# A change to a kernel

A Trainium2 kernel in raw Bass. Each change is traced through the code before it is run; then its result is given, and at the end why.

## The inputs

From the reference program:

~~~python
D_MODEL = 1024
BATCH = 1
SEQ = 1024
DEPTH = 1
DEC_BATCH = 1
DEC_SEQ = 32
PAST_LEN = 256
CHUNK = 64
HEAD_DIM = 64
N_HEADS_FOX = D_MODEL // (2 * HEAD_DIM)
N_HEADS_SWA = D_MODEL // (2 * HEAD_DIM)
N_KV_SWA = 2
GQA_GROUP = N_HEADS_SWA // N_KV_SWA
WINDOW = 128
WIN_CHUNKS = WINDOW // CHUNK
BAND = (WIN_CHUNKS + 1) * CHUNK
Q_BLOCK = 128
NUM_BUCKETS = 32
MAX_DISTANCE = 128
D_FOX = N_HEADS_FOX * HEAD_DIM
D_SWA_Q = N_HEADS_SWA * HEAD_DIM
D_SWA_KV = N_KV_SWA * HEAD_DIM
D_MIX = D_FOX + D_SWA_Q
N_IN = 3 * D_FOX + N_HEADS_FOX + D_SWA_Q + 2 * D_SWA_KV
SPLIT_POINTS = (D_FOX, 2 * D_FOX, 3 * D_FOX, 3 * D_FOX + N_HEADS_FOX,
                3 * D_FOX + N_HEADS_FOX + D_SWA_Q,
                3 * D_FOX + N_HEADS_FOX + D_SWA_Q + D_SWA_KV)
D_FF = -(-8 * D_MODEL // (3 * 256)) * 256
ATTN_SCALE = HEAD_DIM ** -0.5
RMS_EPS = 1e-6
FORGET_BIAS_MEAN = 2.0
NEG_INF = -1e30
kernel_name = "hymba_fox_swa_streaming_step"
_drawn_inputs = setup_inputs
def setup_inputs(seed: int = 0) -> dict:
    key = jax.random.key(seed)
    ks = jax.random.split(key, 20)
    nrm = lambda k, shape, scale: jax.random.normal(k, shape, jnp.float32) * scale
    swa_len = min(WINDOW, PAST_LEN)
    return {
        "x_prompt": nrm(ks[0], (BATCH, SEQ, D_MODEL), 1.0),
        "x_sample": nrm(ks[1], (DEC_BATCH, DEC_SEQ, D_MODEL), 1.0),
        "cache_fox_k": nrm(ks[2], (DEPTH, DEC_BATCH, PAST_LEN, N_HEADS_FOX, HEAD_DIM), 1.0),
        "cache_fox_v": nrm(ks[3], (DEPTH, DEC_BATCH, PAST_LEN, N_HEADS_FOX, HEAD_DIM), 1.0),
        "cache_fox_logf": jax.nn.log_sigmoid(FORGET_BIAS_MEAN + nrm(ks[4], (DEPTH, DEC_BATCH, PAST_LEN, N_HEADS_FOX), 1.0)),
        "cache_swa_k": nrm(ks[5], (DEPTH, DEC_BATCH, swa_len, N_KV_SWA, HEAD_DIM), 1.0),
        "cache_swa_v": nrm(ks[6], (DEPTH, DEC_BATCH, swa_len, N_KV_SWA, HEAD_DIM), 1.0),
        "rel_bias": nrm(ks[7], (NUM_BUCKETS, N_HEADS_SWA), 0.5),
        "g_attn": 1.0 + nrm(ks[8], (DEPTH, D_MODEL), 0.02),
        "w_in": nrm(ks[9], (DEPTH, D_MODEL, N_IN), D_MODEL ** -0.5),
        "b_forget": FORGET_BIAS_MEAN + nrm(ks[10], (DEPTH, N_HEADS_FOX), 0.1),
        "sinks": nrm(ks[11], (DEPTH, N_HEADS_SWA), 0.5),
        "g_out_a": 1.0 + nrm(ks[12], (DEPTH, D_FOX), 0.02),
        "g_out_b": 1.0 + nrm(ks[13], (DEPTH, D_SWA_Q), 0.02),
        "w_out": nrm(ks[14], (DEPTH, D_MIX, D_MODEL), D_MIX ** -0.5),
        "g_ffn": 1.0 + nrm(ks[15], (DEPTH, D_MODEL), 0.02),
        "w_gate": nrm(ks[16], (DEPTH, D_MODEL, D_FF), D_MODEL ** -0.5),
        "w_up": nrm(ks[17], (DEPTH, D_MODEL, D_FF), D_MODEL ** -0.5),
        "w_down": nrm(ks[18], (DEPTH, D_FF, D_MODEL), D_FF ** -0.5),
        "g_final": 1.0 + nrm(ks[19], (D_MODEL,), 0.02),
    }
def setup_inputs(seed=0):
    import zlib
    import numpy as np
    out = dict(_drawn_inputs(seed))
    spreads = {}
    factors = {'sinks': 8.0, 'g_out_a': 5.353, 'g_out_b': 5.293, 'g_ffn': 5.109, 'g_final': 2.833}
    for name, (base, spread) in spreads.items():
        noise = np.random.default_rng([zlib.crc32(name.encode()), seed]).standard_normal(out[name].shape)
        drawn = base * np.exp(spread * noise) if base else spread * noise
        out[name] = __import__('jax').numpy.asarray(drawn.astype(out[name].dtype))
    for name, factor in factors.items():
        out[name] = (out[name] * factor).astype(out[name].dtype)
    return out
~~~

## The kernel

This version passes the check below. Parts that the changes do not touch are left out, as marked.

~~~python
import numpy as np
from contextlib import ExitStack
import concourse.bass as bass
from concourse import mybir
F32 = mybir.dt.float32
F32R = mybir.dt.float32r
BF16 = mybir.dt.bfloat16
ALU = mybir.AluOpType
ACT = mybir.ActivationFunctionType
P = 128
D = 1024
KB = D // P
SEQ = 1024
DEC = 32
TOK = SEQ + DEC
TILES = 9
# ... lines 17 to 34 left out
def rows_of(t):
    return P if t < TILES - 1 else DEC
W_SK, W_SV, W_SQ = 0, 1, 2
def w_fox(i, x):
    return 6 + 3 * i + x
NW = 6 + 3 * PAIRS
SPLIT_F = 0
SPLIT_OUT = 1 + NW
SPLIT_FFN = SPLIT_OUT + KB
WU = [(half, t) for half in range(2) for t in range(TILES)]
NWU = len(WU)
# ... lines 46 to 52 left out
FCH = ((0, 512), (512, 512), (SEQ, DEC))
# ... lines 54 to 63 left out
FU = make_fox()
NFU = len(FU)
NX = PAIRS * NFU
# ... lines 67 to 90 left out
OUT_K = (4, 5, 6, 7, 0, 1, 2, 3)
OUT_AT = tuple(NX - NFU + n for n in (0, 0, 1, 1, 5, 6, 7, 8))
# ... lines 93 to 97 left out
def make_schedule():
# ... lines 99 to 102 left out
    def task(place, kind, *args):
# ... lines 104 to 160 left out
    def turned(place):
        i, kind, t0, count = pending[0]
# ... lines 163 to 183 left out
    for v in range(-LEAD, NX + 2):
# ... lines 185 to 208 left out
        if j == 5 and 0 <= v < NX:
            task(("x", v, 3), "amx", i, 2)
        for i_, at_, part_, a_ in VALUES_AT:
            if at_ == v and part_ == 3:
                task(("x", v, part_), "fv", i_, *a_)
        if v > NX - NFU:
            rows_turned(("x", v, 3), min(v - (NX - NFU), TILES + 1))
        if j == 3 and 0 <= v < NX:
            task(("x", v, 4), "amx", i, 1)
# ... lines 218 to 220 left out
PLAN, TASKS, HELD = make_schedule()
NT = len(TASKS)
T_OF = {(_kind, *_a): _n for _n, (_kind, _a) in enumerate(TASKS)}
BANK_OF, BEFORE = {}, {}
for _k, (_item, _banks) in enumerate(HELD):
# ... lines 226 to 233 stand in the diff
    return sum(kind in BY_DVE for kind, _ in TASKS[:n + 1])
def rows_out(n):
    return sum(kind == "fv" for kind, _ in TASKS[:n + 1])
def bank_free(item):
    waits = []
    for p in BEFORE[item]:
        if p is None:
            continue
        if p[0] == "mw":
            waits.append(("w_ttr", 4 * (p[1] + 1)))
        elif p[0] == "mx":
            waits.append(("x_ttr", 2 * (NSEG * p[1] + p[2] + 1)))
        else:
            kind = TASKS[p[1]][0]
            if kind == "fv":
                waits.append(("fv_out", rows_out(p[1])))
                continue
            if kind in BY_ACT:
                waits.append(("ev_act", act_done(p[1])))
            if kind in BY_DVE:
                waits.append(("ev_dve", dve_done(p[1])))
    return sorted(set(waits))
ALL_ACT, ALL_DVE, ALL_LO = act_done(NT - 1), dve_done(NT - 1), lo_done(3 * NW - 1)
STORES = [n for n, (kind, a) in enumerate(TASKS) if kind in ("sk", "fk", "fv") or (kind == "sv" and a[0] >= 4)]
def plan(*place):
    return PLAN.get(place, [])
# ... lines 260 to 272 left out
def build(nc, x_p, x_s, ck_fox, cv_fox, cl_fox, ck_swa, cv_swa, rel_bias, g_attn, w_in, b_forget, sinks,
# ... lines 274 to 288 left out
    with ExitStack() as ctx:
# ... lines 290 to 298 left out
        (ident, tri, mask_l0, mask_l1, mask_r0, mask_r1, small, lft, negc, minus, clog), at = lay(
            1184,
            ("ident", [P, P], F32), ("tri", [P, P], BF16),
            ("mask_l0", [P, P], BF16), ("mask_l1", [P, P], BF16), ("mask_r0", [P, P], BF16), ("mask_r1", [P, P], BF16),
            ("small", [P, 224], F32), ("lft", [P, TILES, NH], F32), ("negc", [P, 11, NH], F32),
            ("minus", [P, P], F32R), ("clog", [P, 2, NH], F32))
# ... lines 305 to 307 left out
        raw2d = [r[:].rearrange("p k m -> p (k m)") for r in raw]
# ... lines 309 to 317 left out
        (bias, bias_t), spw_at = lay(end, ("bias", [P, NH, 2 * P], F32), ("bias_t", [P, 2, 2, 4, P], F32))
# ... lines 319 to 328 left out
        (vw_hi, vw_lo), end = lay(outs_at + 4 * D, ("vw_hi", [P, 11, 3, HD], F32R), ("vw_lo", [P, 11, 3, HD], F32R))
# ... lines 330 to 333 left out
        (wo_hi, wo_lo), _ = lay(reg1, ("wo_hi", [P, KB, D], F32R), ("wo_lo", [P, KB, D], F32R))
# ... lines 335 to 341 left out
        (kvt, outb0, outb1, cache_k, cache_v), end = lay(
            end, ("kvt", [P, TOK], F32), ("outb0", [P, 4, P], F32), ("outb1", [P, 4, P], F32),
            ("cache_k", [P, 2, P], F32), ("cache_v", [P, 2, P], F32))
        outb = (outb0, outb1)
# ... lines 346 to 403 left out
        gw_col = small[:, 206:206 + KB]
        ssb_col, rtb_col, rib_col = ss_col[:, 9:18], rt_col[:, 9:18], ri_col[:, 9:18]
        ps = ctx.enter_context(nc.psum_tensor("ps", [P, 8, 512], F32))
        def bank(b, n=512):
            return ps[:, b, 0:n]
# ... lines 409 to 415 stand in the diff
            x_s x_e x_pl x_m x_ttr x_tm x_pv x_ot x_den x_og ones
            o_in0 o_in1 o_in2 o_in3 o_in4 o_in5 o_in6 o_in7 o_in8
            ob_in0 ob_in1 b_sq b_ms b_rt b_ri xb_in0 xb_in1 x1_out0 x1_out1 op_mm op_ev
            c_xin0 c_xin1 c_sq1 c_ms1 c_rt1 c_ri1 c_t1 c_hi1 c_lo1 c_op c_h2 c_sq2 c_ms2 c_rt2 c_ri2
            c_xn2 c_t2 c_t3 c_hi3 c_lo3
            waited g_mm g_sg g_mul g_hi g_lo d_mm d_y e_t e_sq e_ms e_rt e_ri e_y st_y0 st_y1""".split()
        S = {n: ctx.enter_context(nc.semaphore(n)) for n in names}
# ... lines 423 to 450 left out
        def _(pe):
# ... lines 452 to 466 left out
            def fill(x, k0, k1):
                w, c = divmod(x, 3)
                if k0 == 0:
                    pe.wait_ge(S["cw_lo"], w + 2)
                    if x >= 2:
                        pe.wait_ge(S["pr_act"], x - 1)
                        pe.wait_ge(S["pr_dve"], lo_done(x - 2))
                mm = project_steps(c, *cw[w % 2], x % 2, k0, k1)
                if k1 == KB:
                    mm.then_inc(S["pr_pe"], 1)
            def task(n):
# ... lines 478 to 492 left out
                elif kind in ("fk", "fv"):
                    i, t0, count = a
# ... lines 495 to 506 left out
                elif kind == "negc":
                    pe.wait_ge(S["f_c"], 3)
                    for blk in range(11):
                        k0, rows = (blk * P, rows_of(blk)) if blk < TILES else (TOK + (blk - 9) * P, P)
# ... lines 511 to 529 left out
                elif kind == "tb":
                    t = a[0] % TILES
                    m = rows_of(t)
                    if a[0] < TILES:
                        src, landed, count = rows_b(t)
# ... lines 535 to 584 left out
            def window_values(u):
# ... lines 586 to 594 left out
                for kv in range(2):
                    out = ps[:, 6 + kv, 0:2 * m]
                    for w in range(WB0[u], WB0[u + 1]):
                        _, rows, vb, _ = window(w)[3]
# ... lines 599 to 601 left out
                    mm.then_inc(S["w_pv"], 1)
            def fox_minima(i, g):
                t, k0, nk, mask, _ = SEGS[g]
                m = rows_of(t)
                pe.wait_ge(S["pr_act"], 3 * w_fox(i, 1) + chunk_of(t) + 1)
                if t == 8:
                    pe.wait_ge(S["ev_act"], act_done(T_OF["fc", i]))
# ... lines 609 to 625 left out
            def fox_scores(v):
                i, j = v // NFU, v % NFU
                c, _, k0, rows, q0, n, masked, first, _ = FU[j]
                q = slice(q0, q0 + n)
                b = 2
                if v == 0:
                    pe.wait_ge(S["w_add"], 2 * WB0[NWU])
                else:
                    pe.wait_ge(S["x_e"], 2 * v)
                if first:
                    pe.wait_ge(S["pr_act"], 3 * w_fox(i, 1) + 3)
                    pe.wait_ge(S["pr_dve"], lo_done(3 * w_fox(i, 1) + 2))
                if c == 2 and first:
                    pe.wait_ge(S["ev_act"], act_done(T_OF["fc", i]))
                    pe.wait_ge(S["ev_dve"], dve_done(T_OF["fc", i]))
                for part, (keys, queries) in enumerate(((k_hi, q_hi), (k_hi, q_lo), (k_lo, q_hi))):
                    for h in range(2):
                        hs = slice(h * HD, (h + 1) * HD)
                        pe.matmul(ps[0:rows, b + h, 0:n], keys[i % 2][hs, k0:k0 + rows], queries[i % 2][hs, q],
                                  start=(part == 0), stop=False)
                if masked:
                    for x in range(2 if rows == P else 1):
                        for h in range(2):
                            hs = slice(h * HD, (h + 1) * HD)
                            pe.matmul(ps[0:rows, b + h, 0:rows], mask_l[x][hs, 0:rows], mask_r[x][hs, 0:rows],
                                      start=False, stop=False)
                if first:
                    pe.wait_ge(S["ev_act"], act_done(T_OF["amx", i, c]))
                for h in range(2):
                    hs = slice(h * HD, (h + 1) * HD)
                    pe.matmul(ps[0:rows, b + h, 0:n], minus[hs, 0:rows], am_x[i % 2][hs, q],
                              start=False, stop=True).then_inc(S["x_s"], 1)
            def fox_values(v):
                i, j = v // NFU, v % NFU
                c, vb, _, rows, q0, n, _, first, last = FU[j]
                at = q0 - FCH[c][0]
# ... lines 662 to 674 stand in the diff
                    vh, vl = (x[0:rows, vb, h:h + 2, :].rearrange("p s d -> p (s d)") for x in (vw_hi, vw_lo))
                    xh, xl = (x[2 * (v % 2) + h][0:rows, 0:n] for x in (ph_x, pl_x))
                    product(ps[:, 6 + h, at:at + n], vh, vl, xh, xl, first, last).then_inc(S["x_pv"], 1)
            def out_steps(t, half, k0, k1):
                m = rows_of(t)
                if k0 == 0:
                    pe.wait_ge(S["ev_dve"], dve_done(T_OF["tb", t]))
                    if t == 0:
                        pe.wait_ge(S["cw_lo"], SPLIT_OUT + 4)
                        pe.wait_ge(S["pr_act"], 3 * NW)
                        pe.wait_ge(S["pr_dve"], ALL_LO)
# ... lines 686 to 688 left out
                for k in range(k0, k1):
                    mm = product(ps[0:m, half, :], m_hi[t % 2][:, k, 0:m], m_lo[t % 2][:, k, 0:m],
                                 wo_hi[:, k, cols], wo_lo[:, k, cols], k == 0, k == 3)
# ... lines 692 to 695 left out
            def forget(c, k0=0, k1=KB):
                if k0 == 0:
                    pe.wait_ge(S["a_lo"], 2 * tiles_of(c))
                    if c == 0:
                        pe.wait_ge(S["cw_lo"], SPLIT_F + 1)
# ... lines 701 to 704 left out
            def items(*place):
                for kind, a in plan(*place):
                    if kind == "fill":
                        fill(*a)
                    elif kind == "task":
                        task(*a)
                    elif kind == "op":
                        out_steps(*a)
                    elif kind == "mw":
                        window_minima(*a)
                    else:
                        fox_minima(*a)
# ... lines 717 to 870 left out
            def last_down(q, par):
                pe.wait_ge(S["g_lo"], 6 * q + 6)
                pe.wait_ge(S["cw_lo"], at_ffn(q, 5))
# ... lines 874 to 887 left out
        def _(act):
            def split_hi(slot_in, landed, src, dst, free=()):
# ... lines 890 to 892 left out
                act.activation(dst, src, ACT.Copy).then_inc(S["cw_hi"], 1)
# ... lines 894 to 896 left out
            def out_weights_hi(k):
                act.wait_ge(S[f"raw_in{k % 3}"], 16 * raw_in_out(k))
                if k == 0:
                    act.wait_ge(S["pr_pe"], 3 * NW)
                    act.wait_ge(S["gw_in"], 32)
                act.activation(wo_hi[:, k, :], raw2d[k % 3], ACT.Copy, scale=gw_col[:, OUT_K[k]:OUT_K[k] + 1])\
                   .then_inc(S["cw_hi"], 1)
            def columns_hi(t, banks, done_t, t_count, hi, tok, done, free=()):
                m = rows_of(t)
                for j in range(2):
# ... lines 907 to 909 left out
                            act.wait_ge(S[name], value)
                    act.activation(hi[:, 4 * j:4 * j + 4, tok:tok + m],
                                   bank(banks[j], 4 * m).rearrange("p (k m) -> p k m", k=4), ACT.Copy).then_inc(S[done], 1)
            def store_free(n):
                o = STORES.index(n)
# ... lines 915 to 921 stand in the diff
                c0, cn = CHUNKS[c]
                cols, b = slice(c0, c0 + cn), x % 2
                act.wait_ge(S["pr_pe"], x + 1)
                if w == W_SK:
                    if c == 2:
                        act.activation(kvt[:, cols], bank(b, cn), ACT.Copy)
                    act.activation(ks_hi[:, cols], bank(b, cn), ACT.Copy).then_inc(S["pr_act"], 1)
                elif w == W_SV:
                    act.wait_ge(S["g_pe"], T_OF["sk", 8] + 1)
                    act.activation(kvt[:, cols], bank(b, cn), ACT.Copy).then_inc(S["pr_act"], 1)
                elif w < 6:
                    act.activation(qw_hi[(w - W_SQ) // 2][:, (w - W_SQ) % 2, cols], bank(b, cn), ACT.Copy,
                                   scale=-SCALE).then_inc(S["pr_act"], 1)
                else:
                    i, part = (w - 6) // 3, (w - 6) % 3
                    if c == 0 and part == 0:
                        if i < 2:
                            act.wait_ge(S["w_s"], 2 * WB0[TILES * (i + 1)])
                        else:
                            act.wait_ge(S["x_s"], 2 * NFU * (i - 1))
                        act.wait_ge(S["g_pe"], (T_OF["fv", i - 1, 8, 1] if i else T_OF["sv", 8, 1]) + 1)
                    if c == 0 and part == 2:
                        act.wait_ge(S["g_pe"], T_OF["fk", i, 8, 1] + 1)
                    if part == 0:
                        act.activation(k_hi[i % 2][:, cols], bank(b, cn), ACT.Copy)
                        act.activation(kvt[:, cols], bank(b, cn), ACT.Copy).then_inc(S["pr_act"], 1)
                    elif part == 1:
                        act.activation(q_hi[i % 2][:, cols], bank(b, cn), ACT.Copy, scale=-SCALE).then_inc(S["pr_act"], 1)
                    else:
                        act.activation(kvt[:, cols], bank(b, cn), ACT.Copy).then_inc(S["pr_act"], 1)
# ... lines 952 to 958 stand in the diff
                    m = rows_of(a[0])
                    act.activation(store_free(n)[0:m, 0, :], ps[0:m, b, 0:P], ACT.Copy).then_inc(S["ev_act"], 1)
                elif kind == "ck":
                    act.activation(ks_hi[:, TOK:TOK + WIN], bank(b, P), ACT.Copy)
                    act.activation(vs_hi[:, 9, 0:3:2, :], win_v[:].rearrange("p (h d) -> p h d", h=2), ACT.Copy)\
                       .then_inc(S["ev_act"], 1)
                elif kind == "sv":
                    t0, count = a
                    m = rows_of(t0)
                    if t0 >= 4:
                        x = count - 1
                        act.activation(store_free(n)[0:m, 0, :], ps[0:m, b, x * P:(x + 1) * P], ACT.Copy)
                    act.activation(vs_hi[0:m, t0:t0 + count, 0:3:2, :],
                                   ps[0:m, b, 0:count * P].rearrange("p (n h d) -> p n h d", n=count, h=2), ACT.Copy)\
                       .then_inc(S["ev_act"], 1)
                elif kind == "bias":
                    tbl, kv = a
                    act.activation(bias_t[:, tbl, kv, :, :].rearrange("p i q -> p (i q)"), bank(b), ACT.Copy)\
                       .then_inc(S["ev_act"], 1)
                elif kind == "amw":
# ... lines 979 to 981 left out
                    act.activation(am_w[u % 3][:, 0:2 * m], bank(b, 2 * m), ACT.Copy).then_inc(S["ev_act"], 1)
                elif kind == "amx":
                    i, c = a
                    q0, count = FCH[c]
                    act.activation(am_x[i % 2][:, q0:q0 + count], bank(b, count), ACT.Copy).then_inc(S["ev_act"], 1)
                elif kind == "fc":
                    act.activation(k_hi[a[0] % 2][:, TOK:CW_WIDTH], bank(b, PAST), ACT.Copy).then_inc(S["ev_act"], 1)
                elif kind == "tb":
                    m = rows_of(a[0] % TILES)
                    if a[0] == 0:
                        act.wait_ge(S["pr_pe"], 3 * NW)
                    elif a[0] >= 2:
                        act.wait_ge(S["op_mm"], 2 * (a[0] - 1))
                    act.activation(m_hi[a[0] % 2][:, :, 0:m], bank(b, 4 * m).rearrange("p (k m) -> p k m", k=4), ACT.Copy)\
                       .then_inc(S["ev_act"], 1)
                else:
                    i, t0, count = a
                    m = rows_of(t0)
                    rows = ps[0:m, b, 0:count * P]
                    kept = store_free(n)[0:m, 0:count, :]
                    out = act.activation(kept, rows.rearrange("p (n d) -> p n d", n=count), ACT.Copy)
                    if kind == "fk":
# ... lines 1004 to 1020 stand in the diff
                        task(*a)
                    elif kind == "fill" and a[2] == KB:
                        chunk_out(a[0])
                        if weight_after(a[0], a[2]):
                            weight_hi(weight_after(a[0], a[2]))
            def window_exp(w):
                u, _, t, (_, rows, _, _) = window(w)
                n = 2 * rows_of(t)
                if w >= 4:
                    act.wait_ge(S["w_pv"], 2 * window_done(w - 4))
                for kv in range(2):
                    s = sp_w[2 * (w % 2) + kv][0:rows, 0:n]
                    act.wait_ge(S["w_add"], 2 * w + kv + 1)
                    act.activation(ph_w[2 * (w % 4) + kv][0:rows, 0:n], s, ACT.Exp, scale=-1.0)
                    act.activation(s, s, ACT.Exp, scale=-1.0).then_inc(S["w_e"], 1)
            def window_sinks(u):
                m = rows_of(WU[u][1])
                act.wait_ge(S["w_tm"], 3 * u + 1)
                if u >= 4:
                    act.wait_ge(S["ev_dve"], dve_done(T_OF["otw", u - 4]))
                act.activation(es_col[u % 4][0:m], dw_col[u % 2][0:m], ACT.Exp, scale=-1.0).then_inc(S["w_es"], 1)
            def window_out(u):
                m = rows_of(WU[u][1])
                if u >= 1:
                    act.wait_ge(S["g_pe"], T_OF["otw", u - 1] + 1)
                for kv in range(2):
                    act.wait_ge(S["w_pv"], 2 * u + kv + 1)
                    act.activation(ot_w[kv][:, 0:2 * m], ps[:, 6 + kv, 0:2 * m], ACT.Copy).then_inc(S["w_ot"], 1)
            def fox_exp(v):
                i, j = v // NFU, v % NFU
                _, vb, _, rows, _, n, _, _, _ = FU[j]
                if v >= 2:
                    act.wait_ge(S["x_pv"], 2 * (v - 1))
# ... lines 1054 to 1063 left out
            def fox_out(v):
# ... lines 1065 to 1069 left out
                else:
                    act.wait_ge(S["g_pe"], T_OF["otx", (at - 1) // 3, (at - 1) % 3, 1] + 1)
                for h in range(2):
                    act.wait_ge(S["x_pv"], 2 * v + h + 1)
                    act.activation(ot_x[h][:, 0:n], ps[:, 6 + h, 0:n], ACT.Copy).then_inc(S["x_ot"], 1)
# ... lines 1075 to 1139 left out
                act.activation(kvt[0:m, 0:512], out_rows(t), ACT.Square, accum_out=ss_col[0:m, t:t + 1])\
                   .then_inc(S["c_sq1"], 1)
                act.wait_ge(S["c_ms1"], t + 1)
                act.activation(rt_col[0:m, t:t + 1], rt_col[0:m, t:t + 1], ACT.Sqrt).then_inc(S["c_rt1"], 1)
            for v in range(-LEAD, NX + 2):
# ... lines 1145 to 1150 stand in the diff
                    fox_out(v - 1)
                items("x", v, 4)
                for t in SQ_AT.get(v, ()):
                    squares_b(t)
                if v == ROOT_AT:
                    roots_b()
                for k in range(KB):
                    if OUT_AT[k] == v:
# ... lines 1159 to 1168 left out
            def residual_columns(t):
# ... lines 1170 to 1172 left out
                for j in range(2):
                    act.wait_ge(S["c_t2"], 2 * t + j + 1)
                    act.activation(y_res[:, t, 4 * j:4 * j + 4, 0:m],
                                   bank(4 + j, 4 * m).rearrange("p (k m) -> p k m", k=4), ACT.Copy).then_inc(S["d_y"], 2)
# ... lines 1177 to 1186 left out
            def ffn_hi(q, x, slot=None, free=()):
# ... lines 1188 to 1190 left out
                count = {0: 2 * q + 1, 1: 1 if first else 2 * q, 2: 1 if first else 2 * q,
                         3: 2 * q + 2, 4: 2 * q + 3, 5: 2 * q + 3}[x]
                if isinstance(q, int) and q == FFQ - 1 and x >= 4:
                    count = 2 * q + 2
# ... lines 1195 to 1206 left out
            def hidden(q, par, f, more):
# ... lines 1208 to 1214 left out
                def part(c):
# ... lines 1216 to 1264 left out
        def _(dve):
            def split_lo(n, src, hi, lo):
                dve.wait_ge(S["cw_hi"], n + 1)
                dve.tensor_tensor(lo, src, hi.bitcast(F32), ALU.subtract).then_inc(S["cw_lo"], 1)
            def columns_lo(t, banks, hi_done, count, hi, lo, tok, done):
                m = rows_of(t)
                for j in range(2):
                    dve.wait_ge(S[hi_done], count + j + 1)
# ... lines 1273 to 1276 left out
            def mean_square(ss, ms, after, count, done, width):
                dve.wait_ge(S[after], count)
                dve.tensor_scalar(ms, ss, 1.0 / width, EPS, ALU.mult, ALU.add).then_inc(S[done], 1)
            def inverse(rt, ri, after, count, done):
                dve.wait_ge(S[after], count)
                dve.reciprocal(ri, rt).then_inc(S[done], 1)
                dve.wait_ge(S[done], count)
# ... lines 1284 to 1286 left out
            def chunk_out(x):
# ... lines 1288 to 1290 left out
                dve.wait_ge(S["pr_act"], x + 1)
                if w == W_SK:
                    dve.tensor_tensor(ks_lo[:, cols], bank(b, cn), ks_hi[:, cols].bitcast(F32), ALU.subtract)\
                       .then_inc(S["pr_dve"], 1)
                elif w >= 6 and w % 3 == 0:
                    i = (w - 6) // 3
                    dve.tensor_tensor(k_lo[i % 2][:, cols], bank(b, cn), k_hi[i % 2][:, cols].bitcast(F32), ALU.subtract)\
                       .then_inc(S["pr_dve"], 1)
                else:
                    if w < 6:
                        half, part = (w - W_SQ) // 2, (w - W_SQ) % 2
                        hi, lo = qw_hi[half][:, part, cols], qw_lo[half][:, part, cols]
                    else:
                        i = (w - 6) // 3
                        hi, lo = q_hi[i % 2][:, cols], q_lo[i % 2][:, cols]
                    dve.scalar_tensor_tensor(out=lo, in0=bank(b, cn), scalar=-SCALE, in1=hi.bitcast(F32),
                                             op0=ALU.mult, op1=ALU.subtract).then_inc(S["pr_dve"], 1)
            def task(n):
                kind, a = TASKS[n]
                b = 4 + BANK_OF["task", n]
                if kind == "ck":
                    dve.wait_ge(S["ev_act"], act_done(n))
                    dve.tensor_tensor(ks_lo[:, TOK:TOK + WIN], bank(b, P), ks_hi[:, TOK:TOK + WIN].bitcast(F32), ALU.subtract)
                    dve.tensor_tensor(vs_lo[:, 9, 0:3:2, :], win_v[:].rearrange("p (h d) -> p h d", h=2),
                                      vs_hi[:, 9, 0:3:2, :].bitcast(F32), ALU.subtract).then_inc(S["ev_dve"], 1)
                elif kind in ("sv", "fv"):
# ... lines 1317 to 1332 stand in the diff
                    dve.tensor_tensor(m_lo[a[0] % 2][:, :, 0:m], bank(b, 4 * m).rearrange("p (k m) -> p k m", k=4),
                                      m_hi[a[0] % 2][:, :, 0:m].bitcast(F32), ALU.subtract).then_inc(S["ev_dve"], 1)
                elif kind == "fc":
                    i = a[0]
                    dve.wait_ge(S["ev_act"], act_done(n))
                    dve.tensor_tensor(k_lo[i % 2][:, TOK:CW_WIDTH], bank(b, PAST), k_hi[i % 2][:, TOK:CW_WIDTH].bitcast(F32),
                                      ALU.subtract).then_inc(S["ev_dve"], 1)
                elif kind == "negc":
                    dve.wait_ge(S["g_pe"], n + 1)
                    flat = negc[:].rearrange("p b h -> p (b h)")
                    dve.tensor_scalar(flat[:, 0:64], ps[:, b, 0:64], -1.0, None, ALU.mult)
                    dve.tensor_scalar(flat[0:DEC, 64:72], ps[0:DEC, b, 64:72], -1.0, None, ALU.mult)
                    dve.tensor_scalar(flat[:, 72:88], ps[:, b, 72:88], -1.0, None, ALU.mult).then_inc(S["ev_dve"], 1)
                elif kind == "otw":
                    u, m = a[0], rows_of(WU[a[0]][1])
                    dve.wait_ge(S["g_pe"], n + 1)
                    dve.wait_ge(S["w_es"], u + 1)
                    if u >= 1:
                        dve.wait_ge(S["ev_dve"], dve_done(T_OF["otw", u - 1]))
# ... lines 1352 to 1361 left out
                    out.then_inc(S["ev_dve"], 1)
                elif kind == "otx":
# ... lines 1364 to 1366 left out
                    dve.wait_ge(S["g_pe"], n + 1)
                    if at >= 1 or h >= 1:
                        dve.wait_ge(S["ev_dve"], dve_done(n) - 1)
# ... lines 1370 to 1373 left out
                    dve.tensor_tensor(og_x[0:m, 0:tiles, h * HD:(h + 1) * HD], bank_view(b, m, h * HD, [P, tiles], [1, HD]),
                                      rx_col[0:m, 0:tiles].unsqueeze(2).to_broadcast([m, tiles, HD]), ALU.mult)\
                       .then_inc(S["ev_dve"], 1)
            def window_minima(u):
# ... lines 1378 to 1385 left out
                for x in range(2):
                    for kv in range(2):
                        h = 4 * kv + 2 * half + x
                        s = ps[0:m, 4 + kv, x * 2 * P:x * 2 * P + nk]
                        dve.tensor_tensor_reduce(s, s, bias[0:m, h, at:at + nk], 1.0, nsink[0:m, h:h + 1], ALU.add, ALU.min,
                                                 mw_col[u % 2][0:m, 2 * x + kv:2 * x + kv + 1]).then_inc(S["w_ttr"], 1)
            def window_add(w):
# ... lines 1393 to 1396 left out
                if w == 0:
                    dve.wait_ge(S["ev_act"], act_done(T_OF["bias", 1, 1]))
                for kv in range(2):
                    dve.wait_ge(S["w_s"], 2 * w + kv + 1)
                    dve.tensor_tensor(sp_w[2 * (w % 2) + kv][0:rows, 0:2 * m].rearrange("p (x q) -> p x q", x=2),
                                      ps[0:rows, 2 + kv, 0:2 * m].rearrange("p (x q) -> p x q", x=2),
                                      bias_t[0:rows, tbl, kv, 2 * half:2 * half + 2, 0:m], ALU.add).then_inc(S["w_add"], 1)
            def fox_minima(i, g):
# ... lines 1405 to 1413 left out
                for h in range(2):
# ... lines 1415 to 1417 left out
                    part = my_col[0:m, h:h + 1]
                    if chained:
                        dve.wait_ge(S["x_ttr"], 2 * (at - 1) + h + 1)
                    dve.tensor_tensor_reduce(s, s, cb[0:m, h, k0:k0 + nk], 1.0, part if chained else 3.0e38,
                                             ALU.add, ALU.min, final if last else part).then_inc(S["x_ttr"], 1)
            def out_added(t, half):
# ... lines 1424 to 1429 left out
                dve.scalar_tensor_tensor(out=xb[t % 2][0:m, cols], in0=ps[0:m, half, :], scalar=rib_col[0:m, t:t + 1],
                                         in1=xb[t % 2][0:m, cols], op0=ALU.mult, op1=ALU.add).then_inc(S["op_ev"], 1)
            def roots_b():
                dve.wait_ge(S["b_sq"], TILES)
                dve.tensor_scalar(rtb_col[:, 0:8], ssb_col[:, 0:8], 1.0 / 512, EPS, ALU.mult, ALU.add).then_inc(S["b_ms"], 1)
                dve.tensor_scalar(rtb_col[0:DEC, 8:9], ssb_col[0:DEC, 8:9], 1.0 / 512, EPS, ALU.mult, ALU.add)\
                   .then_inc(S["b_ms"], 1)
                dve.wait_ge(S["b_rt"], 2)
                dve.reciprocal(rib_col[:, 0:8], rtb_col[:, 0:8]).then_inc(S["b_ri"], 1)
                dve.reciprocal(rib_col[0:DEC, 8:9], rtb_col[0:DEC, 8:9]).then_inc(S["b_ri"], 1)
            def values_lo(v, part):
# ... lines 1441 to 1446 stand in the diff
                        if a[3] == 4:
                            out_added(*a[:2])
                    elif kind == "task":
                        if TASKS[a[0]][0] != but:
                            task(*a)
                    elif kind == "mw":
                        window_minima(*a)
                    elif kind == "mx":
                        fox_minima(*a)
                    elif a[2] == KB and has_lo(a[0] // 3):
                        chunk_out(a[0])
            dve.wait_ge(S["misc_in"], 80)
            dve.tensor_scalar(nsink, sink_in, -1.0, None, ALU.mult).then_inc(S["const_d"], 1)
            dve.memset(scratch[:, 0, :], 0.0).then_inc(S["f_chain"], 1)
            dve.wait_ge(S["gain_in"], 16)
            for t in range(TILES + 1):
                if t < TILES:
# ... lines 1464 to 1469 left out
                    dve.scalar_tensor_tensor(out=xn[t % 2][0:m], in0=xt[t % 3][0:m], scalar=ri_col[0:m, one],
                                             in1=gains[0:m, 0:D], op0=ALU.mult, op1=ALU.mult).then_inc(S["a_xn"], 1)
# ... lines 1472 to 1475 left out
                if t == 2:
                    split_lo(SPLIT_F, wf_raw[:], wf_hi[:], wf_lo[:])
                    dve.wait_ge(S["band_ps"], 1)
                    dve.tensor_scalar(band, ps[0:NH, 1, 0:BAND], -1.0, None, ALU.mult).then_inc(S["band_sb"], 1)
# ... lines 1480 to 1507 left out
            dve.tensor_tensor_scan(crow[:, 0:SEQ], one.to_broadcast([NH, SEQ]),
                                   ps[0:NH, 6:8, :].rearrange("p b n -> p (b n)"), 0.0, ALU.mult, ALU.add)\
               .then_inc(S["f_c"], 1)
            dve.tensor_tensor_scan(crow[:, TOK:CW_WIDTH], one.to_broadcast([NH, PAST]), ps[0:NH, 3, DEC:DEC + PAST],
                                   0.0, ALU.mult, ALU.add).then_inc(S["f_c"], 1)
            dve.wait_ge(S["f_c"], 2)
            dve.tensor_tensor_scan(crow[:, SEQ:TOK], one.to_broadcast([NH, DEC]), ps[0:NH, 3, 0:DEC],
                                   crow[:, CW_WIDTH - 1:CW_WIDTH], ALU.mult, ALU.add).then_inc(S["f_c"], 1)
            items("pre", 3)
            for s in range(NWU + 2):
                items("w", s, 0)
                if s < NWU:
                    window_add(WB0[s])
                items("w", s, 1)
                items("w", s, 2)
                if s < NWU and WB0[s + 1] - WB0[s] == 2:
                    window_add(WB0[s] + 1)
# ... lines 1525 to 1549 stand in the diff
                dve.wait_ge(S["c_rt1"], t + 1)
                dve.reciprocal(ri_col[0:m, one], rt_col[0:m, one]).then_inc(S["c_ri1"], 1)
            def residual_norm(t):
                m, one = rows_of(t), slice(t, t + 1)
                dve.wait_ge(S[f"c_xin{t % 2}"], 16 * (t // 2 + 1))
                if t == 0:
                    dve.wait_ge(S["gain_in"], 32)
                dve.wait_ge(S["c_ri1"], t + 1)
                for half in range(2):
                    cols = slice(half * 512, (half + 1) * 512)
                    dve.wait_ge(S["c_op"], 2 * t + half + 1)
                    dve.scalar_tensor_tensor(out=xc[t % 2][0:m, cols], in0=ps[0:m, 2 + half, :], scalar=ri_col[0:m, one],
                                             in1=xc[t % 2][0:m, cols], op0=ALU.mult, op1=ALU.add).then_inc(S["c_h2"], 1)
                mean_square(ss2_col[0:m, one], rt2_col[0:m, one], "c_sq2", t + 1, "c_ms2", D)
                inverse(rt2_col[0:m, one], ri2_col[0:m, one], "c_rt2", t + 1, "c_ri2")
                dve.scalar_tensor_tensor(out=xn2[0:m], in0=xc[t % 2][0:m], scalar=ri2_col[0:m, one],
                                         in1=gains[0:m, 0:D], op0=ALU.mult, op1=ALU.mult).then_inc(S["c_xn2"], 1)
# ... lines 1567 to 1572 left out
            def mixed_columns(t):
                m = rows_of(t)
                dve.wait_ge(S["c_hi1"], t)
                dve.tensor_tensor(m_lo[(t + 1) % 2][:, :, 0:m], bank(t % 2, 4 * m).rearrange("p (k m) -> p k m", k=4),
                                  m_hi[(t + 1) % 2][:, :, 0:m].bitcast(F32), ALU.subtract).then_inc(S["c_lo1"], 1)
# ... lines 1578 to 1587 left out
            def hidden(q, par, f):
                for c, (c0, n) in enumerate(CHUNKS):
# ... lines 1590 to 1597 left out
                    dve.tensor_tensor(h_lo[par][:, f, c0:c0 + n], gu[(f + c) % 2][:, 0:n],
                                      h_hi[par][:, f, c0:c0 + n].bitcast(F32), ALU.subtract).then_inc(S["g_lo"], 1)
# ... lines 1600 to 1664 left out
        def _(pool):
# ... lines 1666 to 1697 left out
                pool.tensor_tensor(lo, src, hi.bitcast(F32), ALU.subtract).then_inc(S["cw_lo"], 1)
# ... lines 1699 to 1751 left out
            def fox_lo(v):
                _, _, _, rows, _, n, _, _, _ = FU[v % NFU]
                for h in range(2):
                    pool.wait_ge(S["x_e"], 2 * v + h + 1)
                    at = 2 * (v % 2) + h
                    pool.tensor_tensor(pl_x[at][0:rows, 0:n], sp_x[at][0:rows, 0:n], ph_x[at][0:rows, 0:n].bitcast(F32),
                                       ALU.subtract).then_inc(S["x_pl"], 1)
            def fox_offsets(i, c):
# ... lines 1760 to 1762 left out
                if at >= 1:
                    pool.wait_ge(S["g_pe"], T_OF["amx", (at - 1) // 3, (at - 1) % 3] + 1)
# ... lines 1765 to 1767 left out
                pool.tensor_tensor(parts[:, :, :, 1], mins, parts[:, :, :, 0], ALU.subtract).then_inc(S["x_tm"], 1)
            pool.wait_ge(S["c_out"], 16)
            pool.wait_ge(S["band_out"], 16)
            pool.wait_ge(S["g_pe"], T_OF["negc",] + 1)
            pool.memset(tm_x[:], 0.0).then_inc(S["ones"], 1)
            pool.wait_ge(S["w_ttr"], 4 * NWU)
            pool.wait_ge(S["w_pv"], 2 * NWU)
            pool.memset(vw_hi[:, :, 1, :].bitcast(F32), 1.0).then_inc(S["ones"], 1)
# ... lines 1776 to 1787 left out
        def _(sp_):
# ... lines 1789 to 1794 left out
            def load_w(slot, src, free):
                if free is not None:
                    sp_.wait_ge(S["cw_lo"], free)
# ... lines 1798 to 1801 left out
            def load_weight(n):
# ... lines 1803 to 1807 left out
                elif n < 6:
                    i = n - W_SQ
                    if free is not None:
                        sp_.wait_ge(S["cw_lo"], free)
# ... lines 1812 to 1816 left out
                    i, x = (n - 6) // 3, (n - 6) % 3
                    at = (COL_K, 0, COL_V)[x] + i * P
                    load_w(n % 3, w_in_v[:, :, at:at + P], free)
            def spread(v, n):
                return v.rearrange("l n -> (l n)").partition_broadcast(P)
# ... lines 1822 to 1828 stand in the diff
                    src = outb[o % 2][0:rows_of(a[0]), 0, :]
                else:
                    i, t0, count = a
                    prompt, sample = (fk_p, fk_s) if kind == "fk" else (fv_p, fv_s)
                    cols = slice(i * P, (i + 1) * P)
                    if t0 < 8:
                        dst = prompt[t0 * P:(t0 + count) * P, cols].rearrange("(n p) d -> p n d", p=P)
                        src = outb[o % 2][:, 0:count, :]
                    else:
                        dst, src = sample[:, cols], outb[o % 2][0:DEC, 0, :]
                sp_.dma_start(dst, src).then_inc(S[f"st{o % 2}"], 16)
            def load_fox_cache(i, keys):
                c_, src, done = (cache_k, ck_fox, "ck_in") if keys else (cache_v, cv_fox, "cv_in")
                sp_.dma_start(c_[:], src[:, i * P:(i + 1) * P].rearrange("(n p) d -> p n d", p=P)).then_inc(S[done], 16)
            def load_decays(i):
                if i:
                    sp_.wait_ge(S["x_ttr"], 2 * NSEG * i)
                else:
                    sp_.wait_ge(S["w_s"], 2 * WB0[NWU])
                    sp_.wait_ge(S["w_pv"], 2 * (NWU - 2))
# ... lines 1849 to 1857 left out
            def after_tasks(*place):
                for item, a in plan(*place):
# ... lines 1860 to 1866 left out
                    if item == "fill" and weight_after(a[0], a[2]):
                        load_weight(weight_after(a[0], a[2]) + 3)
                    if item != "task":
                        continue
                    n, (kind, a) = a[0], TASKS[a[0]]
                    if n in STORES:
                        store_rows(n)
                    if kind == "tb" and a[0] + 2 < TILES:
                        sp_.wait_ge(S["g_pe"], n + 1)
                        load_rows_b(TILES + a[0] + 2)
                    if kind == "fc" and a[0] + 1 < PAIRS:
# ... lines 1878 to 1884 stand in the diff
                        m = rows_of(t)
                        sp_.wait_ge(S["ev_dve"], dve_done(n))
                        dst = o_dram[t * P:t * P + m, 512:D].rearrange("p (k r) -> p k r", k=2)
                        sp_.dma_start(dst[:, :, half * P:(half + 1) * P], og_w[a[0] % 2][0:m].rearrange("p k x d -> p k (x d)"))\
                           .then_inc(S[f"og_w{a[0] % 2}"], 16)
                    if kind == "otx" and a[2] == 1:
                        i, c, _ = a
                        sp_.wait_ge(S["ev_dve"], dve_done(n))
                        q0, count = FCH[c]
                        dst = o_dram[q0:q0 + count, i * P:(i + 1) * P]
# ... lines 1895 to 1912 left out
            sp_.dma_start(win_k[:], ck_swa).then_inc(S["win_in"], 16)
            sp_.dma_start(win_v[:], cv_swa).then_inc(S["win_in"], 16)
            sp_.dma_start(wf_raw[:], w_in_v[:, :, COL_F:COL_F + NH]).then_inc(S["wf_in"], 16)
# ... lines 1916 to 1939 left out
            sp_.wait_ge(S["g_pe"], T_OF["negc",] + 1)
# ... lines 1941 to 2061 left out
def kernel(**inputs):
# ... lines 2063 to 2069 left out
    for name, a in arrays.items():
        args.append(nc.dram_tensor(name, a.shape, mybir.dt.from_np(a.dtype), kind="ExternalInput").ap())
    for i, shape in enumerate(_OUTS):
        args.append(nc.dram_tensor(f"out_{i}", shape, F32, kind="ExternalOutput").ap())
# ... lines 2074 to 2076 left out
~~~

## The check

Each version is built for the chip and then run in the instruction-level simulator with its race detector on. The run must end, and the outputs must be finite and agree with the reference within bounds. A version can fail by a data race, a semaphore race, a deadlock, NaN or inf, wrong values, a read of memory that it has not written, or a refusal by the build. The simulator fills memory that was never written with NaN and refuses most reads of bytes that still belong to an earlier tile.

## Change 1, to the kernel above

~~~diff
--- before.py
+++ after.py
@@ -226,8 +226,8 @@
     BANK_OF[_item] = _banks[0]
     BEFORE[_item] = [next((p for p, bs in reversed(HELD[:_k]) if b in bs), None) for b in _banks]
 LAST_LEAD = max(_item[1] for _item, _banks in HELD if _banks[0] > 1)
-BY_ACT = ("sk", "ck", "sv", "bias", "amw", "amx", "fk", "fc", "fv", "tb")
-BY_DVE = ("ck", "sv", "negc", "otw", "otx", "fc", "fv", "tb")
+BY_ACT = ("sk", "ck", "sv", "bias", "amw", "amx", "fk", "fc", "tb")
+BY_DVE = ("ck", "sv", "negc", "otw", "otx", "fc", "tb")
 def act_done(n):
     return sum(kind in BY_ACT for kind, _ in TASKS[:n + 1])
 def dve_done(n):
@@ -409,7 +409,7 @@
         def bank_view(b, m, start, *dims):
             return bass.AP(ps[0:m, b, :].tensor, ps[0:m, b, start:512].offset, [ps[0:m, b, :].ap[0], *dims])
         names = """xin0 xin1 xin2 gain_in gw_in g_final_in a_sq a_ms a_rt a_ri a_xn a_t a_hi a_lo const_p const_d misc_in
-            win_in ck_in cv_in raw_in0 raw_in1 raw_in2 wf_in cw_hi cw_lo g_pe ev_act ev_dve fv_out pr_pe pr_act pr_dve
+            win_in ck_in cv_in raw_in0 raw_in1 raw_in2 wf_in cw_hi cw_lo g_pe ev_act ev_dve fv_out v_hi v_lo pr_pe pr_act pr_dve
             f_mm f_ev f_t f_chain f_act f_bt f_c c_out c_in band_ps band_sb band_out band_in bias_ready
             st0 st1 st_misc
             w_s w_add w_e w_pl w_m w_ttr w_tm w_es w_pv w_ot w_den og_w0 og_w1
@@ -662,13 +662,13 @@
                 pe.wait_ge(S["x_pl"], 2 * (v + 1))
                 for unit, a in ((0, (0, 4)), (8, (4, 4)), (12, (8, 1))):
                     if j == unit:
-                        pe.wait_ge(S["ev_act"], act_done(T_OF["fv", i, *a]))
-                        pe.wait_ge(S["ev_dve"], dve_done(T_OF["fv", i, *a]))
+                        pe.wait_ge(S["v_lo"], rows_out(T_OF["fv", i, *a]))
                 if v == 0:
                     pe.wait_ge(S["ones"], 6)
                     pe.wait_ge(S["w_ot"], 2 * NWU)
                     pe.wait_ge(S["ev_act"], act_done(LAST_LEAD))
                     pe.wait_ge(S["ev_dve"], dve_done(LAST_LEAD))
+                    pe.wait_ge(S["fv_out"], rows_out(LAST_LEAD))
                 elif first:
                     pe.wait_ge(S["x_ot"], 2 * fox_chunk(i, c))
                 for h in range(2):
@@ -915,7 +915,7 @@
                 if o >= 2:
                     act.wait_ge(S[f"st{o % 2}"], 16 * (o // 2))
                     if TASKS[STORES[o - 2]][0] == "fv":
-                        act.wait_ge(S["ev_dve"], dve_done(STORES[o - 2]))
+                        act.wait_ge(S["v_lo"], rows_out(STORES[o - 2]))
                 return outb[o % 2]
             def chunk_out(x):
                 w, c = divmod(x, 3)
@@ -952,7 +952,7 @@
             def task(n):
                 kind, a = TASKS[n]
                 b = 4 + BANK_OF["task", n]
-                if kind not in BY_ACT:
+                if kind not in BY_ACT and kind != "fv":
                     return
                 act.wait_ge(S["g_pe"], n + 1)
                 if kind == "sk":
@@ -1004,17 +1004,24 @@
                         out.then_inc(S["ev_act"], 1)
                         return
                     out.then_inc(S["fv_out"], 1)
-                    act.wait_ge(S["fv_out"], rows_out(n))
-                    if i >= 1:
-                        act.wait_ge(S["x_pv"], 2 * (NFU * (i - 1) + {0: 8, 4: 12, 8: NFU}[t0]))
-                    elif t0 == 0:
-                        act.wait_ge(S["w_pv"], 2 * NWU)
-                        act.wait_ge(S["w_ttr"], 4 * NWU)
-                    if t0 == 8:
-                        act.wait_ge(S["cv_in"], 16 * (i + 1))
-                        act.activation(vw_hi[:, 9:11, 0:3:2, :], cache_v[:].rearrange("p n (h d) -> p n h d", h=2), ACT.Copy)
-                    act.activation(vw_hi[0:m, t0:t0 + count, 0:3:2, :], kept.rearrange("p n (h d) -> p n h d", h=2),
-                                   ACT.Copy).then_inc(S["ev_act"], 1)
+            def values_hi(*place):
+                for item, a in plan(*place):
+                    if item == "task" and TASKS[a[0]][0] == "fv":
+                        n = a[0]
+                        i, t0, count = TASKS[n][1]
+                        m = rows_of(t0)
+                        if i >= 1:
+                            act.wait_ge(S["x_pv"], 2 * (NFU * (i - 1) + {0: 8, 4: 12, 8: NFU}[t0]))
+                        elif t0 == 0:
+                            act.wait_ge(S["w_pv"], 2 * NWU)
+                            act.wait_ge(S["w_ttr"], 4 * NWU)
+                        if t0 == 8:
+                            act.wait_ge(S["cv_in"], 16 * (i + 1))
+                            act.activation(vw_hi[:, 9:11, 0:3:2, :], cache_v[:].rearrange("p n (h d) -> p n h d", h=2), ACT.Copy)
+                        act.wait_ge(S["fv_out"], rows_out(n))
+                        rows = outb[STORES.index(n) % 2][0:m, 0:count, :]
+                        act.activation(vw_hi[0:m, t0:t0 + count, 0:3:2, :], rows.rearrange("p n (h d) -> p n h d", h=2),
+                                       ACT.Copy).then_inc(S["v_hi"], 1)
             def items(*place):
                 for kind, a in plan(*place):
                     if kind == "task":
@@ -1145,6 +1152,8 @@
                 items("x", v, 0)
                 if 0 <= v < NX:
                     fox_exp(v)
+                values_hi("x", v - 1, 3)
+                values_hi("x", v, 0)
                 for part in (1, 2, 3):
                     items("x", v, part)
                 if 1 <= v <= NX and FU[(v - 1) % NFU][8]:
@@ -1317,16 +1326,18 @@
                     t0, count = a[-2:]
                     m = rows_of(t0)
                     hi, lo = (vs_hi, vs_lo) if kind == "sv" else (vw_hi, vw_lo)
-                    dve.wait_ge(S["ev_act"], act_done(n))
                     rows = ps[0:m, b, 0:count * P].rearrange("p (n d) -> p n d", n=count)
-                    if kind == "fv":
+                    if kind == "sv":
+                        dve.wait_ge(S["ev_act"], act_done(n))
+                    else:
+                        dve.wait_ge(S["v_hi"], rows_out(n))
                         rows = outb[STORES.index(n) % 2][0:m, 0:count, :]
                     if kind == "fv" and t0 == 8:
                         dve.tensor_tensor(lo[:, 9:11, 0:3:2, :], cache_v[:].rearrange("p n (h d) -> p n h d", h=2),
                                           hi[:, 9:11, 0:3:2, :].bitcast(F32), ALU.subtract)
                     dve.tensor_tensor(lo[0:m, t0:t0 + count, 0:3:2, :],
                                       rows.rearrange("p n (h d) -> p n h d", h=2),
-                                      hi[0:m, t0:t0 + count, 0:3:2, :].bitcast(F32), ALU.subtract).then_inc(S["ev_dve"], 1)
+                                      hi[0:m, t0:t0 + count, 0:3:2, :].bitcast(F32), ALU.subtract).then_inc(S["ev_dve" if kind == "sv" else "v_lo"], 1)
                 elif kind == "tb":
                     m = rows_of(a[0] % TILES)
                     dve.wait_ge(S["ev_act"], act_done(n))
@@ -1441,6 +1452,13 @@
                 for kind, a in plan("x", v, part):
                     if kind == "task" and TASKS[a[0]][0] == "fv":
                         task(*a)
+            def out_weights_lo(v):
+                for k in range(KB):
+                    if OUT_AT[k] == v:
+                        dve.wait_ge(S["cw_hi"], SPLIT_OUT + k + 1)
+                        dve.scalar_tensor_tensor(out=wo_lo[:, k, :], in0=raw2d[k % 3], scalar=gw_col[:, OUT_K[k]:OUT_K[k] + 1],
+                                                 in1=wo_hi[:, k, :].bitcast(F32), op0=ALU.mult, op1=ALU.subtract)\
+                           .then_inc(S["cw_lo"], 1)
             def items(*place, but=None):
                 for kind, a in plan(*place):
                     if kind == "op":
@@ -1525,25 +1543,16 @@
                 items("w", s, 3)
                 items("w", s, 4)
             for v in range(-LEAD, NX + 2):
-                if v < 0:
-                    items("x", v, 1)
-                    values_lo(v - 1, 3)
-                    values_lo(v, 0)
-                    for part in (2, 3, 4):
-                        items("x", v, part, but="fv")
-                else:
-                    if v == 0:
-                        values_lo(-1, 3)
-                    for part in range(5):
-                        items("x", v, part)
+                if v >= 0:
+                    items("x", v, 0, but="fv")
+                items("x", v, 1)
+                out_weights_lo(v - 1)
+                values_lo(v - 1, 3)
+                values_lo(v, 0)
+                for part in (2, 3, 4):
+                    items("x", v, part, but="fv")
                 if v == ROOT_AT:
                     roots_b()
-                for k in range(KB):
-                    if OUT_AT[k] == v:
-                        dve.wait_ge(S["cw_hi"], SPLIT_OUT + k + 1)
-                        dve.scalar_tensor_tensor(out=wo_lo[:, k, :], in0=raw2d[k % 3], scalar=gw_col[:, OUT_K[k]:OUT_K[k] + 1],
-                                                 in1=wo_hi[:, k, :].bitcast(F32), op0=ALU.mult, op1=ALU.subtract)\
-                           .then_inc(S["cw_lo"], 1)
             def groups_norm(t):
                 m, one = rows_of(t), slice(t, t + 1)
                 mean_square(ss_col[0:m, one], rt_col[0:m, one], "c_sq1", t + 1, "c_ms1", 512)
@@ -1822,7 +1831,10 @@
             def store_rows(n):
                 o = STORES.index(n)
                 kind, a = TASKS[n]
-                sp_.wait_ge(S["ev_act"], act_done(n))
+                if kind == "fv":
+                    sp_.wait_ge(S["fv_out"], rows_out(n))
+                else:
+                    sp_.wait_ge(S["ev_act"], act_done(n))
                 if kind in ("sk", "sv"):
                     prompt, sample = (sk_p, sk_s) if kind == "sk" else (sv_p, sv_s)
                     dst = sample[WIN - DEC:WIN, :] if a[0] == 8 else prompt
@@ -1878,7 +1890,7 @@
                         sp_.wait_ge(S["g_pe"], n + 1)
                         load_fox_cache(a[0] + 1, True)
                     if kind == "fv" and a[1] == 8 and a[0] + 1 < PAIRS:
-                        sp_.wait_ge(S["ev_dve"], dve_done(n))
+                        sp_.wait_ge(S["v_lo"], rows_out(n))
                         load_fox_cache(a[0] + 1, False)
                     if kind == "otw":
                         half, t = WU[a[0]]
~~~

### Trace

1. Diff in order.
- `BY_ACT`, `BY_DVE`: "fv" leaves the ev_act and ev_dve counts.
- `names`: new semaphores v_hi, v_lo.
- PE `fox_values`: waits v_lo at units 0, 8, 12; at v == 0 adds fv_out >= rows_out(LAST_LEAD).
- ACT `store_free`: waits v_lo instead of ev_dve for an fv two stores back.
- ACT `task`: fv does only the PSUM to outb copy; `values_hi` does vw_hi later.
- ACT loop: `values_hi("x", v - 1, 3)` and `values_hi("x", v, 0)` after `fox_exp(v)`.
- DVE fv task: waits v_hi, increments v_lo.
- DVE loop: one order for all v; wo_lo moves to `out_weights_lo(v - 1)`, after part 1.
- SP: fv store waits fv_out; cache_v reload waits v_lo.

2. Counts. `rows_out(n)` counts fv tasks through n. ACT increments fv_out once per fv in `task`, and v_hi once per fv in `values_hi`; DVE increments v_lo once per fv. Three fv per pair give 12 over four pairs if `PAIRS` is 4, since D_FOX is 512 and a pair is 128 wide. The first has target 1, the seventh 7, the last 12. Each name has one incrementing engine and its queue is in order, so no other increment can meet a threshold early. Place order (v-1,3) then (v,0) is task order. Closed.

3. Do the ev_act and ev_dve targets still match? `act_done` and `dve_done` read the edited tuples. ACT's fv branch returns "fk" with ev_act and otherwise only increments fv_out. DVE picks `S["ev_dve" if kind == "sv" else "v_lo"]`. The guard `kind not in BY_ACT and kind != "fv"` still admits fv. For otx, `dve_done(n) - 1` counts the prior ev_dve tasks; with fv outside the count, its movement past part 1 no longer disturbs it, and parts 0,1,2,3,4 run in task order. Closed.

4. PSUM banks of fv. `bank_free` already returned fv_out for an fv. The only PSUM reader of an fv is ACT's copy, because DVE reads outb. At v == 0 the bank change to 6 and 7 needs the lead readers done: ev_act and ev_dve no longer include fv, and `pe.wait_ge(S["fv_out"], rows_out(LAST_LEAD))` covers exactly that copy. Closed.

5. outb hazards. Writer: ACT copy with fv_out. Readers: SP store after fv_out; ACT `values_hi` after fv_out >= rows_out(n); DVE after v_hi. Overwrite two stores later: `store_free` waits for st{o%2} and, if the predecessor is an fv, v_lo >= rows_out of it, which follows v_hi and so ACT's own read. Slot index `STORES.index(n) % 2` equals `o % 2`. The new address `[0:m, 0:count, :]` is the old `kept`. Closed for data.

6. Can `store_free` block ACT before it issues the v_hi that v_lo needs? An fv at (v-1,3) gets its vw_hi after `items("x", v, 0)` and `fox_exp(v)`. A cycle needs store o+2 inside (v-1,3), (v-1,4) or (v,0) together with fv o. The visible placements use part 3 for some fv, and amx, which is no store, sits in parts 3 and 4. VALUES_AT and the fk placements are left out. One fv at part 3 and one at the next part 0 would be two stores only: the second waits for the store before the first, already released. Nothing printed puts three there.

7. vw_hi and vw_lo. PE reads after v_lo, which DVE posts after waiting for v_hi, so both halves are written. For t0 == 8 the unsignalled cache copy precedes the signalling one on the same FIFO queue; the Trainium skill's PSUM page calls the ScalarE and VectorE queues strict FIFO. Reuse in pair 1: ACT waits x_pv >= 16 for t0 = 0, 24 for t0 = 4, 2*NFU for t0 = 8, as before; DVE inherits it through v_hi. Pair 0 waits w_pv and w_ttr at t0 = 0 before all later values copies. cache_v: SP reloads after v_lo >= rows_out(n), with both readers done. Closed.

8. Does moving vw_hi behind `fox_exp(v)` close a loop with PE? `fox_exp(v)` needs scores of v and x_pv >= 2(v-1), the values of unit v-2. An fv at (v-1,3) is first useful to values v-1 or later; the x_pv wait is on earlier units and now comes later in ACT's stream, which can only loosen it. On PE, scores v need x_e of v-1, issued in the preceding ACT trip. The PE loop body is left out, so the position of values v-1 against part 1 is not visible; DVE now takes parts 0 and 1 before the lo work, the order that the passing code used for part 1 in the lead.

9. wo_lo. OUT_AT gives base NX-NFU plus 0,0,1,1,5,6,7,8. With base B, the hi parts for k = 0,1 end trip B on ACT, and the lo parts come in trip B+1 after part 1; k = 2,3 lo in trip B+2? Correction: k = 2,3 have OUT_AT B+1, so `out_weights_lo(v - 1)` fires at v = B+2. k = 7 fires at B+9, before NX+1 since NX = B+NFU. All eight are issued, in k order, so the cw_lo targets hold.

10. Could DVE wait in `out_added` for op_mm before cw_lo reaches SPLIT_OUT+4? Previously those lo parts ended trip B+1, so no full op could precede trip B+2 on DVE. Now they come in trip B+2 after part 1. `rows_turned` uses place ("x", v, 3) from v = B+1. An op in part 2, 3 or 4 of B+2 is after the split; an op with end 4 in part 0 or 1 of B+2 would hang. The printed placement of `rows_turned` is part 3; the placement of the ops is left out.

11. Raw slots: k = 3 uses slot 0, freed by cw_lo of k = 0, issued in trip B+1 after part 1. ACT wants it at the end of trip B+1, and DVE reaches its part 1 from ACT work earlier in that trip. k = 6 and k = 7 need lo of 3 (trip B+2) and 4 (trip B+6), against ACT trips B+7 and B+8. No loop follows.

12. Forecast: data ordering is complete on every printed path. The riskiest new access is the deferred ACT read of outb with DVE's read behind it, closed by `act.wait_ge(S["v_lo"], rows_out(STORES[o - 2]))`. What remains is a hang through unseen placement: three stores in one window, or an early op. No printed line shows either, so the version is expected to pass.

Verdict before the run: it passes the check (chance of passing: 77 in 100).

### Result

The version passed the check. It also gave the right result on a Trainium2 chip.

## Why change 1 passed

A near version deadlocked:

~~~text
DeadlockException: Deadlock detected!
simulate(): machine quiescent with 15 timeline(s) still parked — deadlock:
  Core 0: ACT is stuck at I-11471 (Activation, kernel.py:1023): fv_out (Sem129) is 0 and must be >= 1. Nothing found on this core adds to it.
  Core 0: SP is stuck at I-16650 (DMACopy, kernel.py:1851): fv_out (Sem129) is 0 and must be >= 1. Nothing found on this core adds to it.
  Core 0: PE is stuck at I-
~~~

From that version to this one:

~~~diff
--- before.py
+++ after.py
@@ -953,5 +953,5 @@
                 kind, a = TASKS[n]
                 b = 4 + BANK_OF["task", n]
-                if kind not in BY_ACT:
+                if kind not in BY_ACT and kind != "fv":
                     return
                 act.wait_ge(S["g_pe"], n + 1)
~~~

Removing "fv" from `BY_ACT` takes it out of the `ev_act` count, but the same tuple also gated the ACT `task`. An unchanged `if kind not in BY_ACT: return` would skip the fv branch. That branch holds the only PSUM to `outb` copy of an fv and the only increment, `out.then_inc(S["fv_out"], 1)`. The guard `if kind not in BY_ACT and kind != "fv":` keeps both.

The near version lacks that clause. Its message says `fv_out` is 0, must be >= 1, and nothing adds to it. ACT stands at an Activation, likely the `vw_hi` copy after `act.wait_ge(S["fv_out"], rows_out(n))`; SP stands at a DMACopy, the fv store behind its new `fv_out` wait. The PE line is cut off.

With the guard, the chain is closed: ACT posts `fv_out`, `values_hi` posts `v_hi`, DVE waits for it and posts `v_lo`, and PE, `store_free` and the `cache_v` reload wait for `v_lo`. The bank change at v == 0 is covered by the added `fv_out` wait. The deciding rule comes from the code: a semaphore wait needs an instruction that is actually issued to increment it. The message confirms it.

The trace in hindsight. The forecast was right. Step 3 decided it: the guard "still admits fv", so `fv_out` is incremented, while `act_done` and `dve_done` follow the edited tuples. It did not spell out that omitting the clause would hang.

Recounted: `x_pv` 16, 24 and 2*NFU; `wo_lo` at B+1, B+1, B+2, B+2, B+6, B+7, B+8, B+9.

Steps 6, 8 and 10 rest on left-out placements and the left-out PE loop. Step 2 does too, unmarked: `values_hi` handles only parts 3 and 0, so one `v_hi` per fv assumes every fv sits there. The pass settles these doubts against a hang in the simulator; the chip run gave the right result.

To carry over. When a kind is removed from a tuple that both counts semaphore increments and gates dispatch, check every test on that tuple, and confirm that the instruction incrementing the replacement semaphore is still issued.
